# A change to a kernel

A Trainium2 kernel in Tile. Each change is traced through the code before it is run; then its result is given, and at the end why.

## The inputs

From the reference program:

~~~python
D_MODEL = 1024
BATCH = 1
SEQ = 256
DEPTH = 1
ATT_HEAD_DIM = 64
ATT_HEADS = 8
ATT_GROUPS = ((128, 1), (512, 4), (2048, 16))
N_ATT_GROUPS = 3
ATT_QK_WIDTH = N_ATT_GROUPS * ATT_HEADS * ATT_HEAD_DIM
ATT_OUT_WIDTH = ATT_HEADS * ATT_HEAD_DIM
ATT_BLOCK = 128
NEG_INF = -1e30
HG_HEADS = 8
HG_EXPAND = 128
HG_WIDTH = HG_HEADS * HG_EXPAND
HG_HEAD_V = HG_WIDTH // HG_HEADS
HG_CHUNK = 32
RMS_EPS = 1e-6
SPLIT_SIZES = (ATT_QK_WIDTH,) * 3 + (HG_WIDTH,) * 4 + (D_MODEL,) * 2
N_IN = 3 * ATT_QK_WIDTH + 4 * HG_WIDTH + 2 * D_MODEL
N_EXPERTS = 64
TOP_K = 8
N_EXPERT_GROUPS = 8
TOPK_GROUPS = 4
EXPERT_FF = 256
SHARED_FF = 256
ROUTED_SCALE = 2.5
MOE_BLOCK = 512
PLE_DIM = 256
LN_EPS = 1e-5
DEEPNORM_ALPHA = (2.0 * DEPTH) ** 0.25
DEEPNORM_BETA = (8.0 * DEPTH) ** -0.25
kernel_name = 'hybrid_dilated_attn_hgrn2_moe_block'
~~~

The reference program's inputs, by name, type and shape:

~~~text
x: float32 [1, 256, 1024]
p: float32 [1, 1, 256, 256]
w_in: float32 [1, 1024, 10752]
hgrn_lb_logits: float32 [2, 1024]
hgrn_norm_w: float32 [1, 1024]
w_branch_att: float32 [1, 512, 1024]
w_branch_hgrn: float32 [1, 1024, 1024]
w_out: float32 [1, 1024, 1024]
ln1_w: float32 [1, 1024]
ln1_b: float32 [1, 1024]
router_w: float32 [1, 1024, 64]
router_bias: float32 [1, 64]
expert_w_gate: float32 [1, 64, 1024, 256]
expert_w_up: float32 [1, 64, 1024, 256]
expert_w_down: float32 [1, 64, 256, 1024]
shared_w_gate: float32 [1, 1024, 256]
shared_w_up: float32 [1, 1024, 256]
shared_w_down: float32 [1, 256, 1024]
ple_gate_w: float32 [1, 1024, 1024]
ple_proj_w: float32 [1, 256, 1024]
ln2_w: float32 [1, 1024]
ln2_b: float32 [1, 1024]
~~~

## The kernel

This version passes the check below. Parts that the changes do not touch are left out, as marked.

~~~python
from collections import deque
from contextlib import ExitStack
from itertools import count
import numpy as np
import concourse.bass as bass
import concourse.tile as tile
from concourse import mybir
from concourse._compat import with_exitstack
F32 = mybir.dt.float32
F32R = mybir.dt.float32r
I32 = mybir.dt.int32
AF = mybir.ActivationFunctionType
OP = mybir.AluOpType
PSUM = bass.MemoryType.PSUM
S = 256
D = 1024
KT = D // 128
AH = 8
NE = 64
SLOTS = 64
ALPHA = 2.0 ** 0.25
LN_EPS = 1e-5
RMS_EPS = 1e-6
BIG = 3.0e38
NO_SLOT = 1024.0
PIN, PE_FIXED, HALVES = 4, True, 15
SB = 3
WARM, YB, TB, W2 = 8, 2, 2, 3
SHARED_AT = 11
ROUTER_SPLIT = 4
SLOW, EMB_AT = ((0, 1), (0, 1, 2)), 5
X_MUL, Q0 = 1, 1
X_AT, C_AT = 0, 0
RING_A, RING_B, RING_C, RING_X, QUADS, STOP = 9, 6, 2, 2, 16, ""
ATT_CHUNKS, V_CHUNKS, I_CHUNKS, G_CHUNKS, HG_CHUNKS, MERGE_CHUNKS = 12, 6, 4, 4, 8, 8
C_ID, C_TRI, C_IOTA, C_W = 0, 128, 256, 320
def by_parity(ap):
    return ap.rearrange("p (a c) -> p c a", c=2)
def parity_order(ap):
    return ap.rearrange("p (c a) -> p c a", c=2)
@with_exitstack
def tile_block(ctx: ExitStack, tc: tile.TileContext, a, out: bass.AP):
    nc = tc.nc
    act, dve, pool, pe = nc.scalar, nc.vector, nc.gpsimd, nc.tensor
    CP = AF.Copy
    const = ctx.enter_context(tc.tile_pool(name="const", bufs=1))
    free = deque()
    def add_slots(pl, n, back=0):
        for _ in range(n):
            free.insert(back if back else len(free), (pl, n))
    def add_ring(n, side, name, back=0):
        add_slots(ctx.enter_context(tc.tile_pool(name=name, bufs=1, side=side, reuse_waits="tile")), n, back)
    def slot(dt=F32):
        pl, n = free[0]
        free.rotate(-1)
        return pl.tile([128, 2048], dt, name="raw", tag="raw", bufs=n)
    def load(dst, src, ordered=False):
        ins = nc.sync.dma_start(dst, src)
        if ordered:
            tc.keep_in_program_order(ins)
    def raw(src, w=2048, parts=1, ordered=False):
        t = slot()
        for n in range(parts):
            c = slice(w * n // parts, w * (n + 1) // parts)
            load(t[:, c], src[:, c], ordered)
        return t
    add_ring(RING_A, "left", "ring_a")
    px0 = ctx.enter_context(tc.tile_pool(name="ringx", bufs=1))
    fixed = {"pe": False}
    def pinned(ins):
        if fixed["pe"]:
            tc.keep_in_program_order(ins)
    def mm(o, l, r, start=True, stop=True):
        pinned(pe.matmul(o, l, r, start=start, stop=stop))
    def transpose(o, t):
        pinned(pe.transpose(o, t, ident))
    ple = ExitStack()
    ptg = ple.enter_context(tc.tile_pool(name="ptg", bufs=1))
    t1 = ExitStack()
    p1 = t1.enter_context(tc.tile_pool(name="p1", bufs=1))
    ppj = t1.enter_context(tc.tile_pool(name="ppj", bufs=2, space=PSUM))
    def split(pl, src, n, tag, bufs, lo_engine=None):
        hi = pl.tile([128, n], F32R, name=tag + "h", tag=tag + "h", bufs=bufs)
        lo = pl.tile([128, n], F32R, name=tag + "l", tag=tag + "l", bufs=bufs)
        act.activation(hi, src, CP)
        (lo_engine or dve).tensor_sub(lo, src, hi.bitcast(F32))
        return hi, lo
    def pieces(src, n, *engine):
        r = [split(p1, src[:, c:c + 512], 512, "w", WB, *engine) for c in range(0, n, 512)]
        return [p[0] for p in r], [p[1] for p in r]
    ph = ExitStack()
    pm = ph.enter_context(tc.tile_pool(name="pm", bufs=1, space=PSUM, reuse_waits="tile"))
    pvs = ExitStack()
    pv = pvs.enter_context(tc.tile_pool(name="pv", bufs=1, side="right", reuse_waits="tile"))
    patt = ExitStack()
    pa = patt.enter_context(tc.tile_pool(name="pa", bufs=1, side="right", reuse_waits="tile"))
    xr, first = slot(), slot()
    xhi, xlo = (px0.tile([128, 2048], F32R, name=n, tag="raw", bufs=RING_X).rearrange("p (k t) -> p k t", k=KT)
# ... lines 99 to 105 left out
    zero = pa.tile([128, 128], F32, name="zero")
    dve.memset(zero, 0.0)
    idle = pm.tile([128, 128], F32, name="idle", tag="y", bufs=1)
    for _ in range(WARM):
        mm(idle, zero, zero)
    cst = const.tile([128, C_W], F32, name="cst")
    dist = pa.tile([128, 2, 512], F32, name="dist")
# ... lines 113 to 117 left out
    def token_major(chunks, evac, spare=False):
        ps = [pm.tile([128, 512], F32, name="pj", tag="s", bufs=SB) if spare else
              ppj.tile([128, 512], F32, name="pj", tag="pj") for _ in range(2)]
        for half in range(2):
# ... lines 122 to 133 left out
    WB = 6
    order = {"parity": False}
    def tok(i, kt):
        if order["parity"]:
            return [by_parity(x[:, kt, :])[:, i] for x in (xhi, xlo)]
        return [x[:, kt, 128 * i:128 * i + 128] for x in (xhi, xlo)]
    def transposed(chunk, engines=(None, None)):
        ps = ppj.tile([128, 2, S], F32, name="pj", tag="pj")
        for b in range(2):
            hi, lo = pieces(chunk[:, 1024 * b:1024 * b + 1024], 1024, engines[b])
            project(ps[:, b], hi, lo, xhi, xlo, KT)
        return ps
    def project(o, whi, wlo, vhi, vlo, nk):
        for kt in range(nk):
            p, ws = kt // 4, slice(128 * (kt % 4), 128 * (kt % 4) + 128)
            mm(o, whi[p][:, ws], vhi[:, kt], start=kt == 0, stop=False)
            mm(o, whi[p][:, ws], vlo[:, kt], start=False, stop=False)
            mm(o, wlo[p][:, ws], vhi[:, kt], start=False, stop=kt == nk - 1)
    win = a["win"]
    nchunk = [0]
    def next_win():
        t = raw(win[nchunk[0]], parts=4 if nchunk[0] == 1 else 1) if nchunk[0] else first
        nchunk[0] += 1
        return t
    yatt_hi = p1.tile([128, 4, S], F32R, name="yatt_hi")
    yatt_lo = p1.tile([128, 4, S], F32R, name="yatt_lo")
    vt = pa.tile([128, 2, 1536], F32, name="vt")
    order["parity"] = True
    for g in range(3):
        def ev(i, ps, g=g):
            if i:
                dve.tensor_copy(vt[:, i, 512 * g:512 * g + 512], ps)
            else:
                act.activation(vt[:, i, 512 * g:512 * g + 512], ps, CP)
# ... lines 168 to 172 left out
    def qk_pair():
        r = []
        for g in range(3):
            ps = transposed(next_win())
            q = pa.tile([128, S], F32, name=f"q{g}", bufs=2)
            k = pa.tile([128, S], F32, name=f"k{g}", bufs=2)
            act.activation(parity_order(q), by_parity(ps[:, 0]), CP, scale=0.125)
            dve.tensor_copy(parity_order(k), by_parity(ps[:, 1]))
            r.append((q, k))
        return r
    def attention(hp, qk):
        yp = pm.tile([128, S], F32, name="yp", tag="y", bufs=1)
        heads = [slice(64 * hh, 64 * hh + 64) for hh in range(2)]
        for i in range(2):
            qs = slice(128 * i, 128 * i + 128)
            scs, pTs = [], []
            for hh in range(2):
                scs.append(pm.tile([128, 512], F32, name="sc", tag="s", bufs=SB))
# ... lines 191 to 194 left out
            for hh in range(2):
                bias = pa.tile([128, 512], F32, name="bias", bufs=2)
                pool.tensor_scalar(bias, dist[:, i], 2.0 ** -(2 * hp + hh + 1), None, op0=OP.mult)
                st = pa.tile([128, 4], F32, name="st", bufs=4)
                pr = pa.tile([128, 512], F32, name="pr", bufs=2)
# ... lines 200 to 205 left out
                pt = pm.tile([128, 4, 128], F32, name="pt", tag="p", bufs=5 - SB)
                for b in range(4):
                    pe.transpose(pt[:, b], pr[:, 128 * b:128 * b + 128], ident)
                pT = pa.tile([128, 4, 128], F32, name="pT", bufs=3)
# ... lines 210 to 223 left out
    vi = pv.tile([128, 2, D], F32, name="vi")
    gs = pv.tile([128, 2, D], F32, name="gs")
    def values(dst, cols):
        for c in cols:
            def ev(i, ps, c=c, dst=dst):
                cs = slice(512 * c, 512 * c + 512)
                th = pv.tile([128, 512], F32, name="th", bufs=1)
                act.activation(th, ps, AF.Tanh, scale=0.5)
                dve.scalar_tensor_tensor(dst[:, i, cs], th, 1.0, ps, op0=OP.add, op1=OP.mult)
            token_major([next_win(), next_win()], ev)
    values(vi, (0, 1))
    patt.close()
    yhg_hi = p1.tile([128, AH, S], F32R, name="yhg_hi")
    yhg_lo = p1.tile([128, AH, S], F32R, name="yhg_lo")
    phg = ExitStack()
    pg = phg.enter_context(tc.tile_pool(name="pg", bufs=1, side="right", reuse_waits="tile"))
    lbl = pg.tile([128, 2, AH], F32, name="lbl")
    load(lbl, a["lbt"])
    gain = pg.tile([128, AH], F32, name="gain")
    load(gain, a["gain"])
    dve.tensor_scalar(gain, gain, 0.5, None, op0=OP.mult)
    lm = pg.tile([128, AH], F32, name="lm")
    le = pg.tile([128, 2, AH], F32, name="le")
    coef = pg.tile([128, 5, AH], F32, name="coef")
# ... lines 248 to 259 left out
    for b in range(2):
        d1.append(pg.tile([128, S], F32, name=f"d1{b}"))
        kt_.append(pg.tile([128, 4 * 128 + 4 * S], F32, name=f"kt{b}"))
        am.append(pg.tile([128, 384], F32, name=f"am{b}"))
# ... lines 264 to 266 left out
    amask = pg.tile([128, 384], I32, name="amask")
    nc.gpsimd.dma_start(amask, a["amask"])
    def rsqrt(pl, y, v, n):
        t = pl.tile([128, n], F32, name="rt", tag="rt", bufs=2)
        dve.tensor_scalar(y.bitcast(I32), v.bitcast(I32), 1, None, op0=OP.logical_shift_right)
        dve.tensor_scalar(y.bitcast(I32), y.bitcast(I32), -1.0, 1597463007.0, op0=OP.mult, op1=OP.add)
        for _ in range(3):
            dve.tensor_mul(t, y, y)
            dve.scalar_tensor_tensor(t, t, -0.5, v, op0=OP.mult, op1=OP.mult)
            dve.scalar_tensor_tensor(y, t, 1.5, y, op0=OP.add, op1=OP.mult)
    def hgrn(h, og, ss):
        ps = transposed(next_win(), (pool, None))
        b = h % 2
        w = {n: pg.tile([128, S], F32, name=n, bufs=2) for n in ("ht", "hf", "hk", "hp", "hr", "hq")}
# ... lines 281 to 291 left out
        K = [kb[:, 128 * c:128 * c + 128] if c < 4 else kb[:, 256 * c - 512:256 * c - 256] for c in range(8)]
        for c, st in ((0, 128), (4, S)):
# ... lines 294 to 300 left out
        ap = pm.tile([128, 384], F32, name="ap", tag="s", bufs=SB)
# ... lines 302 to 306 left out
        tp = pm.tile([128, 3, 128], F32, name="tp", tag="p", bufs=5 - SB)
        for j in range(3):
            pe.transpose(tp[:, j], am[b][:, 128 * j:128 * j + 128], ident)
        aT = pg.tile([128, 3, 128], F32, name="aT", bufs=2)
        act.activation(aT, tp, CP)
        op = pm.tile([128, 2, 128], F32, name="op", tag="s", bufs=SB)
# ... lines 313 to 318 left out
        for i in range(2):
            sq = pg.tile([128, 128], F32, name="sq", bufs=2)
            act.activation(sq, op[:, i], AF.Square, accum_out=ss[:, 2 * l + i:2 * l + i + 1])
    def hgrn_out(h0, og, ss):
        rs = pg.tile([128, 8], F32, name="rs", bufs=2)
        dve.tensor_scalar(ss, ss, 1.0 / 128, RMS_EPS, op0=OP.mult, op1=OP.add)
        rsqrt(pg, rs, ss, 8)
        for l in range(4):
# ... lines 327 to 330 left out
            yp = pm.tile([128, S], F32, name="yp", tag="y", bufs=1)
# ... lines 332 to 336 left out
    def gates():
        gp = transposed(next_win())
        t = ptg.tile([128, 2, S], F32, name="tg", bufs=4)
        act.activation(t, gp, AF.Tanh, scale=0.5)
        return t
    tgs = []
    for h0 in (0, 4):
        og = pg.tile([128, 4, 2, 128], F32, name="og", bufs=1)
        ss = pg.tile([128, 8], F32, name="ss", bufs=2)
# ... lines 346 to 355 left out
    px = ctx.enter_context(tc.tile_pool(name="px", bufs=1, side="right", reuse_waits="tile"))
    pxx = ctx.enter_context(tc.tile_pool(name="pxx", bufs=1, side="right", reuse_waits="tile"))
    x1 = pxx.tile([128, 2 * D], F32, name="x1", tag="raw", bufs=1).rearrange("p (i d) -> p i d", i=2)
# ... lines 359 to 361 left out
    pb = pme.enter_context(tc.tile_pool(name="pb", bufs=1, reuse_waits="tile"))
    pmx = pme.enter_context(tc.tile_pool(name="pmx", bufs=1, space=PSUM, reuse_waits="tile"))
    warm = px.tile([128, 1], F32, name="warm")
    mix = [[pmx.tile([128, 512], F32, name=f"mix{i}{f}") for f in range(2)] for i in range(2)]
    wo = None
    for j in range(8):
        wab = raw(a["wab"][j], 1536)
        tg = tgs.pop(0)
        ah = pmx.tile([128, 2, S], F32, name="ah", bufs=2)
# ... lines 371 to 377 left out
        mh = pb.tile([128, S], F32R, name="mh", bufs=2)
        ml = pb.tile([128, S], F32R, name="ml", bufs=2)
# ... lines 380 to 391 left out
        if j < 4:
            tgs.append(gates())
        if j == 3:
            add_slots(px0, RING_X)
            act.activation(warm, tgs[-1][:, 0, 0:1], AF.Sigmoid)
    rw, lnw = slot(), slot().rearrange("p (n d) -> p n d", n=2)
    wr, rb = rw[:, 0:KT * NE], rw[:, KT * NE:KT * NE + NE]
    load(wr, a["router"])
    load(rb, bcast(a["rbias"], NE))
    load(lnw[:, 0], bcast(a["ln1w"], D))
    load(lnw[:, 1], bcast(a["ln1b"], D))
    junk = rw[:, 1024:2048]
    st = px.tile([128, 5, 2], F32, name="st1")
    for i in range(2):
        for f in range(2):
            c = slice(512 * f, 512 * f + 512)
            dve.scalar_tensor_tensor(x1[:, i, c], x1[:, i, c], ALPHA, mix[i][f], op0=OP.mult, op1=OP.add,
                                     accum_out=st[:, f, i:i + 1])
        dve.tensor_scalar(st[:, 2, i:i + 1], st[:, 0, i:i + 1], st[:, 1, i:i + 1], -1.0 / D, op0=OP.add, op1=OP.mult)
        act.activation(junk, x1[:, i], AF.Square, bias=st[:, 2, i:i + 1], accum_out=st[:, 3, i:i + 1])
        for f in range(2):
            c = slice(512 * f, 512 * f + 512)
            dve.scalar_tensor_tensor(x1[:, i, c], x1[:, i, c], st[:, 2, i:i + 1], lnw[:, 0, c],
                                     op0=OP.add, op1=OP.mult)
    dve.tensor_scalar(st[:, 3], st[:, 3], 1.0 / D, LN_EPS, op0=OP.mult, op1=OP.add)
    rsqrt(px, st[:, 4], st[:, 3], 2)
    for f in range(2):
        for i in range(2):
            c = slice(512 * f, 512 * f + 512)
            dve.scalar_tensor_tensor(x1[:, i, c], x1[:, i, c], st[:, 4, i:i + 1], lnw[:, 1, c],
                                     op0=OP.mult, op1=OP.add)
    pT = raw(a["pt"].rearrange("p k t -> p (k t)"), 512)[:, :512]
    phi, plo = split(p1, pT, 512, "w", WB, pool)
    pw = raw(a["plep"])
    pws = [pieces(pw[:, 1024 * kt:1024 * kt + 1024], 1024, pool) for kt in range(2)]
    emb = [[None, None], [None, None]]
    for f in range(2):
        if f:
            ps = [pmx.tile([128, 512], F32, name="ah", bufs=2) for _ in range(2)]
        else:
            ps = [ppj.tile([128, 512], F32, name="pj", tag="pj") for _ in range(2)]
        for i in range(2):
# ... lines 434 to 439 left out
            emb[i][f] = ptg.tile([128, 512], F32, name="tg", bufs=4)
# ... lines 441 to 447 left out
    rounds = px.tile([128, 1], I32, name="rounds")
    posm = px.tile([128, 2, NE], F32, name="posm")
    gates2 = px.tile([128, 2, NE, 2], F32R, name="gates2")
    pacc = ctx.enter_context(tc.tile_pool(name="pacc", bufs=1, space=PSUM, reuse_waits="tile"))
    t2 = ExitStack()
    pm2 = t2.enter_context(tc.tile_pool(name="pm2", bufs=1, space=PSUM, reuse_waits="tile"))
    def bank(tag, shape=(128, 512)):
        return pm2.tile(list(shape), F32, name=tag, tag=tag, bufs=2)
    def acc_bank(shape=(128, 512)):
        return pacc.tile(list(shape), F32, name="acc", tag="acc", bufs=4)
    px2 = ctx.enter_context(tc.tile_pool(name="px2", bufs=1, side="right", reuse_waits="tile"))
    xh = px2.tile([128, 2, D], F32R, name="xh")
    xl = px2.tile([128, 2, D], F32R, name="xl")
    bd = ExitStack()
    pbd = bd.enter_context(tc.tile_pool(name="pbd", bufs=1, reuse_waits="tile"))
    def dense(chunks, evac, ps, slow):
        kt = 0
        for r, n in chunks:
            for k in range(n):
                whi, wlo = split(pbd, r[:, 512 * k:512 * k + 512], 512, "w2", W2, pool if kt in slow else None)
                for i in range(2):
                    ts = slice(128 * i, 128 * i + 128)
                    mm(ps[i], x1h[:, kt, ts], whi, start=kt == 0, stop=False)
                    mm(ps[i], x1l[:, kt, ts], whi, start=False, stop=False)
                    mm(ps[i], x1h[:, kt, ts], wlo, start=False, stop=kt == KT - 1)
                kt += 1
                if kt == KT:
                    for i in range(2):
                        evac(i, ps[i])
                yield
    fixed["pe"] = PE_FIXED
    late = tc.keep_in_program_order
    x1h = pbd.tile([128, KT, S], F32R, name="x1h")
    one = px2.tile([128, 128], F32R, name="one")
    act.activation(one, ident, CP)
    wrh, wrl = split(pbd, wr, KT * NE, "w2", W2, pool)
    x1l = pbd.tile([128, KT, S], F32R, name="x1l")
    for k2 in range(4):
        ps = acc_bank((128, 2, S))
        for k in range(2):
            kt = 2 * k2 + k
            for i in range(2):
                transpose(ps[:, k, 128 * i:128 * i + 128], x1[:, i, 128 * kt:128 * kt + 128])
        ks = slice(2 * k2, 2 * k2 + 2)
        act.activation(x1h[:, ks], ps, CP)
        dve.tensor_sub(x1l[:, ks], ps, x1h[:, ks].bitcast(F32))
    for i in range(2):
        late(act.activation(xh[:, i], x1[:, i], CP))
        pool.tensor_sub(xl[:, i], x1[:, i], xh[:, i].bitcast(F32))
    add_slots(pxx, 1, X_AT)
    lg = bank("t")[:NE, :S]
    def ev_ple(f):
        def ev(i, ps):
            o = emb[i][f]
            act.activation(ps, ps, AF.Sigmoid)
            late(dve.tensor_mul(o, o, ps))
        return ev
    gated = [dense([(raw(a["pleg"][2 * f + n]), 4) for n in range(2)], ev_ple(f),
                   [acc_bank() if f else bank("g") for _ in range(2)], SLOW[f]) for f in range(2)]
    for kt in range(KT):
        if kt == ROUTER_SPLIT:
            next(gated[0])
        ws = slice(NE * kt, NE * kt + NE)
        mm(lg, wrh[:, ws], x1h[:, kt], start=kt == 0, stop=False)
        mm(lg, wrh[:, ws], x1l[:, kt], start=False, stop=False)
        mm(lg, wrl[:, ws], x1h[:, kt], start=False, stop=kt == KT - 1)
    lgs = pbd.tile([128, S], F32, name="lgs")[:NE]
    act.activation(lgs, lg, CP)
    tr = bank("t", (128, 2, NE))
    next(gated[0])
    for i in range(2):
        pinned(pe.transpose(tr[:, i], lgs[:, 128 * i:128 * i + 128], ident[:NE, :NE]))
    R = lambda n, *sh: pbd.tile([128, *sh], F32, name=n)
    sel = R("sel", 2, NE)
    gate = R("gate", 2, NE)
    act.activation(gate, tr, AF.Sigmoid)
    dve.tensor_add(sel, gate, rb[:, None, :].to_broadcast([128, 2, NE]))
    v = sel.rearrange("p i (g e) -> p (i g) e", e=8)
    hi, lo = v, None
    for w in (4, 2, 1):
        nh, nl = R(f"th{w}", 16, w), R(f"tl{w}", 16, w)
        dve.tensor_max(nh, hi[:, :, :w], hi[:, :, w:])
        dve.tensor_tensor(nl, hi[:, :, :w], hi[:, :, w:], op=OP.min)
        if lo is not None:
            m2 = R(f"tm{w}", 16, w)
            dve.tensor_max(m2, lo[:, :, :w], lo[:, :, w:])
            dve.tensor_max(nl, nl, m2)
        hi, lo = nh, nl
    gsc, gtop, grep = R("gsc", 2, 8), R("gtop", 2, 8), R("grep", 2, 8)
    dve.tensor_add(gsc.rearrange("p i g -> p (i g)")[:, :, None], hi, lo)
    for i in range(2):
        dve.max(gtop[:, i], gsc[:, i])
    dve.memset(gtop[:, :, 4:], BIG)
    for i in range(2):
        dve.match_replace(grep[:, i], gtop[:, i], gsc[:, i], 2 * -BIG / 2.5)
    dve.tensor_scalar(grep, grep, 2 * -BIG / 2.5, None, op0=OP.is_equal)
    em, top = R("em", 2, NE), R("top", 2, 8)
    dve.memset(em, -BIG)
    dve.copy_predicated(em.rearrange("p i (g e) -> p (i g) e", e=8),
                        grep.rearrange("p i g -> p (i g)").bitcast(I32)[:, :, None].to_broadcast([128, 16, 8]), v)
    for i in range(2):
        dve.max(top[:, i], em[:, i])
        dve.match_replace(em[:, i], top[:, i], em[:, i], BIG)
    dve.tensor_scalar(em, em, BIG, None, op0=OP.is_equal)
    den, rden = R("den", 2), R("rden", 2)
    dve.tensor_mul(gate, gate, em)
    dve.reduce_sum(den, gate, axis=mybir.AxisListType.X)
    dve.reciprocal(rden, den)
    for i in range(2):
        dve.tensor_scalar(gate[:, i], gate[:, i], rden[:, i:i + 1], 2.5, op0=OP.mult, op1=OP.mult)
    act.activation(gates2[:, :, :, 0], gate, CP)
    dve.tensor_sub(gates2[:, :, :, 1], gate, gates2[:, :, :, 0].bitcast(F32))
    ones = R("ones", 1)
    pool.memset(ones, 1.0)
    ones = ones.to_broadcast([128, 128])
    pos = bank("t", (128, 3, NE))
    for _ in gated[0]:
        pass
    tri = cst[:, C_TRI:C_TRI + 128]
    mm(pos[:, 0], tri, em[:, 0])
    mm(pos[:, 1], ones, em[:, 0], stop=False)
    mm(pos[:, 1], tri, em[:, 1], start=False)
    mm(pos[:, 2], ones, em[:, 0], stop=False)
    mm(pos[:, 2], ones, em[:, 1], start=False)
    dve.scalar_tensor_tensor(posm, pos[:, 0:2], -NO_SLOT, em, op0=OP.add, op1=OP.mult)
    dve.tensor_scalar(posm, posm, NO_SLOT, None, op0=OP.add)
    cnt = R("cnt", 1)
    dve.reduce_max(cnt, pos[:, 2], axis=mybir.AxisListType.X)
    dve.tensor_scalar(cnt, cnt, float(SLOTS - 1), None, op0=OP.add)
    dve.tensor_copy(rounds, cnt)
    dve.tensor_scalar(rounds, rounds, 6, None, op0=OP.logical_shift_right)
    acc = [[None, None], [None, None]]
    def add_emb(f):
        for i in range(2):
            hi, lo = (pbd.tile([128, 512], F32R, name=n, tag=n, bufs=W2) for n in ("w2h", "w2l"))
            act.activation(hi, emb[i][f], CP)
            late(dve.tensor_sub(lo, emb[i][f], hi.bitcast(F32)))
            acc[i][f] = acc_bank()
            for n, part in enumerate((hi, lo)):
                mm(acc[i][f], one, part, start=n == 0, stop=False)
    for _ in range(EMB_AT):
        next(gated[1])
    add_emb(0)
    for _ in gated[1]:
        pass
    fixed["pe"] = False
    add_emb(1)
    bd.close()
    ple.close()
    add_ring(RING_C, "left", "ring_c", C_AT)
    p2 = t2.enter_context(tc.tile_pool(name="p2", bufs=1, reuse_waits="tile"))
    p3, p4 = (t2.enter_context(tc.tile_pool(name=n, bufs=1, reuse_waits="tile")) for n in ("p3", "p4"))
    nxe = count()
    def new_xe(shape):
        pl, n = (p4, 2) if next(nxe) % 6 < 2 else (p3, 4)
        return pl.tile(shape, F32, name="xe", bufs=n)
    iota = cst[:, C_IOTA:C_IOTA + NE]
    def one_hot(pl, pos_of, n, by=pool):
        s = pl.tile([128, 2, 64 * n], F32R, name="sel1", bufs=2)
        for i in range(2):
            for e in range(n):
                by.tensor_scalar(s[:, i, 64 * e:64 * e + 64], iota, pos_of(i)[:, e:e + 1], None, op0=OP.is_equal)
        return s
    def gather(new, bk, s, n, xe):
        for k2 in range(4):
            xe.append(new([128, 2, 64 * n]))
            ps = bk("t", (128, 2, 64 * n))
            for k in range(2):
                kt = 2 * k2 + k
                ks = slice(128 * kt, 128 * kt + 128)
                for i in range(2):
                    mm(ps[:, k], xh[:, i, ks], s[:, i], start=i == 0, stop=False)
                    mm(ps[:, k], xl[:, i, ks], s[:, i], start=False, stop=i == 1)
            act.activation(xe[k2], ps, CP)
            yield
    def swiglu(pl, ps, tag, bufs):
        h = pl.tile([128, 256], F32, name=tag, bufs=bufs)
        act.activation(h, ps[:, 0:256], AF.Sigmoid)
        for n in range(2):
            dve.tensor_mul(h, h, ps[:, 256 * n:256 * n + 256])
        return h
    def experts(pl, bk, xe, off, s, gates, w, add, before=(), steps=(iter(()),) * 4):
        gu = bk("g")
        for kt in range(KT):
            for e in range(2):
                mm(gu[64 * e:64 * e + 64], xe[kt // 2][:, kt % 2, off + 64 * e:off + 64 * e + 64],
                   w[e][kt // 4][:, 512 * (kt % 4):512 * (kt % 4) + 512], start=kt == 0, stop=kt == KT - 1)
            if kt == 3:
                next(steps[0], None)
        h = swiglu(pl, gu, "h", 1)
        next(steps[1], None)
        tr = bk("t", (128, 260))
        for i in range(2):
            transpose(tr[:, 128 * i:128 * i + 128], s[:, i, off:off + 128].bitcast(F32))
        for i in range(2):
            mm(tr[:, 256:260], s[:, i, off:off + 128], gates(i).rearrange("p e n -> p (e n)"), start=i == 0, stop=i == 1)
        sT = pl.tile([128, S], F32R, name="sT", bufs=TB)
        act.activation(sT, tr[:, 0:256], CP)
        gsl = pl.tile([128, 1], F32, name="gsl", bufs=3)
        for e in range(2):
            dve.reduce_sum(gsl[64 * e:64 * e + 64], tr[64 * e:64 * e + 64, 256 + 2 * e:258 + 2 * e],
                           axis=mybir.AxisListType.X)
        for _ in before:
            pass
        tr = bk("t", (128, 2, 128))
        for ft in range(2):
            transpose(tr[:, ft], h[:, 128 * ft:128 * ft + 128])
        hT = pl.tile([128, 2, 128], F32, name="hT", bufs=1)
        dve.tensor_copy(hT, tr)
        next(steps[2], None)
        parts = []
        for f in range(2):
            y = bk("g")
            for ft in range(2):
                for e in range(2):
                    mm(y[64 * e:64 * e + 64], hT[:, ft, 64 * e:64 * e + 64],
                       w[e][2][:, 1024 * f + 512 * ft:1024 * f + 512 * ft + 512], start=ft == 0, stop=ft == 1)
            yh = pl.tile([128, 512], F32R, name="yh", bufs=YB)
            yl = pl.tile([128, 512], F32R, name="yl", bufs=YB)
            act.activation(yh, y, CP, scale=gsl)
            dve.scalar_tensor_tensor(yl, y, gsl, yh.bitcast(F32), op0=OP.mult, op1=OP.subtract)
            parts.append((yh, yl))
        def scatter(f):
            for i in range(2):
                add(i, f, sT[:, 128 * i:128 * i + 128], parts[f])
                yield
        next(steps[3], None)
        for _ in scatter(0):
            pass
        return scatter(1)
    def shared(pl):
        gu = [raw(a["shgu"][n], ordered=True) for n in range(2)]
        dn = raw(a["shd"], ordered=True)
        keep = slot(F32R)
        xT = [slot(F32R).rearrange("p (k t) -> p k t", k=KT) for _ in range(2)]
        hth, htl, rest = (keep[:, c:c + 512] for c in (0, 512, 1024))
        ah, al = rest[:, 0:128], rest[:, 128:256]
        act.activation(ah, ident, CP, scale=ALPHA)
        dve.scalar_tensor_tensor(al, ident, ALPHA, ah.bitcast(F32), op0=OP.mult, op1=OP.subtract)
        for i in range(2):
            for f in range(2):
                for l, r in ((ah, xh), (ah, xl), (al, xh)):
                    mm(acc[i][f], l, r[:, i, 512 * f:512 * f + 512], start=False, stop=False)
        def split_into(hi, lo, c):
            act.activation(hi, c, CP)
            dve.tensor_sub(lo, c, hi.bitcast(F32))
        def splits(chunks):
            t = None
            for n, c in enumerate(chunks):
                if n % 2 == 0:
                    t = slot(F32R)
                hi, lo = (t[:, 512 * k:512 * k + 512] for k in (2 * (n % 2), 2 * (n % 2) + 1))
                split_into(hi, lo, c)
                yield hi, lo
        for x, t in zip((xh, xl), xT):
            for k2 in range(4):
                ps = bank("t", (128, 2, S))
                for k in range(2):
                    kt = 2 * k2 + k
                    for i in range(2):
                        transpose(ps[:, k, 128 * i:128 * i + 128], x[:, i, 128 * kt:128 * kt + 128].bitcast(F32))
                if k2 % 2:
                    act.activation(t[:, 2 * k2:2 * k2 + 2], ps, CP)
                else:
                    dve.tensor_copy(t[:, 2 * k2:2 * k2 + 2], ps)
        ps = [bank("g") for _ in range(2)]
        for kt, (whi, wlo) in enumerate(splits([r[:, 512 * k:512 * k + 512] for r in gu for k in range(4)])):
            for i in range(2):
                hi, lo = (t[:, kt, 128 * i:128 * i + 128] for t in xT)
                mm(ps[i], hi, whi, start=kt == 0, stop=False)
                mm(ps[i], lo, whi, start=False, stop=False)
                mm(ps[i], hi, wlo, start=False, stop=kt == KT - 1)
        hs = [swiglu(pl, ps[i], "h", 1) for i in range(1)]
        yield
        hT = bank("t", (128, 2, S))
        for i in range(2):
            if i:
                hs.append(swiglu(pl, ps[i], "h", 1))
            for ft in range(2):
                transpose(hT[:, ft, 128 * i:128 * i + 128], hs[i][:, 128 * ft:128 * ft + 128])
        split_into(hth, htl, hT.rearrange("p f t -> p (f t)"))
        ws = splits([dn[:, 512 * k:512 * k + 512] for k in range(4)])
        for f in range(2):
            yield
            for ft in range(2):
                whi, wlo = next(ws)
                for i in range(2):
                    c = slice(256 * ft + 128 * i, 256 * ft + 128 * i + 128)
                    for l, r in ((hth, whi), (htl, whi), (hth, wlo)):
                        mm(acc[i][f], l[:, c], r, start=False, stop=False)
    stats = px.tile([128, 2, 2, 6], F32, name="stats")
    def quad(q):
        s, xe = one_hot(px2, lambda i: posm[:, i, 4 * q:4 * q + 4], 4, pool if q else dve), []
        return s, xe, gather(new_xe, bank, s, 4, xe)
    def norm_weights(rows, lw):
        for r in range(4):
            ps = bank("t")
            mm(ps, ident[:4, r:r + 1].to_broadcast([4, 128]), rows)
            act.activation(lw[:, r // 2, 512 * (r % 2):512 * (r % 2) + 512], ps, CP)
            yield
    s, xe, steps = quad(0)
    for _ in steps:
        pass
    rest, none = (), iter(())
    fixed["pe"] = PE_FIXED
    for q in range(QUADS):
        if q + 1 < QUADS:
            nxt, xnxt, steps = quad(q + 1)
            fill = (none, steps, steps, none), (none, steps, steps, none)
        else:
            rows, lw = slot()[:4, :512], slot().rearrange("p (n d) -> p n d", n=2)
            for n, v in enumerate(("ln2w", "ln2b")):
                load(rows[2 * n:2 * n + 2], a[v].rearrange("(r f) -> r f", r=2), True)
            fill = (norm_weights(rows, lw),) * 4, (none,) * 4
        for pr in range(2):
            e0 = 4 * q + 2 * pr
            if q == SHARED_AT and pr == 0:
                sh = shared(p2)
                for _ in rest:
                    pass
                rest = ()
                next(sh)
                chained = (next(sh) for _ in (next(steps, None),))
                fill = (sh, steps, chained, sh), fill[1]
            w = [[], []]
            for n in range(3):
# ... lines 774 to 776 left out
                for part in range(parts):
                    for e in range(2):
                        c = slice(2048 * part // parts, 2048 * (part + 1) // parts)
                        load(w[e][n][:, c], a["exp"][3 * (e0 + e) + n][:, c], q >= PIN)
            def add(i, f, l, halves, last=e0 + 2 == NE):
                for n, r in enumerate(halves):
                    mm(acc[i][f], l, r, start=False, stop=last and n == 1)
                if last:
                    dve.bn_stats(stats[:, i, f], acc[i][f])
            rest = experts(p2, bank, xe, 128 * pr, s, lambda i: gates2[:, i, e0:e0 + 2], w, add, rest, fill[pr])
        s, xe = nxt, xnxt
    for _ in rest:
        pass
    fixed["pe"] = False
    t2.close()
    def last_norm(acc, stats, lw):
        with tc.tile_pool(name="pf", bufs=1, reuse_waits="tile") as pf:
            st = pf.tile([128, 2, 2], F32, name="st2")
            nm = pf.tile([128, 2], F32, name="nm2")
            rs = pf.tile([128, 2], F32, name="rs2")
            o = [[pf.tile([128, 512], F32, name=f"o{i}{f}") for f in range(2)] for i in range(2)]
# ... lines 798 to 808 left out
            def scaled(i, f, w, then):
                dve.scalar_tensor_tensor(o[i][f], o[i][f], rs[:, i:i + 1], lw[:, w, cols[f]], op0=OP.mult, op1=then)
# ... lines 811 to 821 left out
    pair_no = px.tile([128, 1], F32, name="pair_no")
    with tc.If(nr > 1):
# ... lines 824 to 828 left out
        with tc.For_i(1, nr, 1):
            dve.tensor_scalar(posm, posm, -float(SLOTS), None, op0=OP.add)
            dve.memset(pair_no, 0.0)
            with tc.For_i(0, 3 * NE, 6) as c0:
                with tc.tile_pool(name="po", bufs=1) as po, \
                        tc.tile_pool(name="pmo", bufs=1, space=PSUM, reuse_waits="tile") as pmo:
                    def obank(tag, shape=(128, 512)):
                        return pmo.tile(list(shape), F32, name=tag, tag=tag, bufs=2)
# ... lines 837 to 843 left out
                    mine = po.tile([128, 2, NE], F32, name="mine")
                    junk = po.tile([128, NE], F32, name="junk", bufs=2)
                    pp = po.tile([128, 2, 2], F32, name="pp")
                    gp = po.tile([128, 2, 2, 2], F32, name="gp")
                    gp2 = po.tile([128, 2, 2, 2], F32R, name="gp2")
# ... lines 849 to 859 left out
                    for _ in gather(lambda shape: po.tile(shape, F32, name="xe", bufs=4), obank, s, 2, xe):
                        pass
                    def add(i, f, l, halves):
                        ps = obank("t")
                        for n, r in enumerate(halves):
                            mm(ps, l, r, start=n == 0, stop=n == 1)
                        dve.tensor_add(total[i][f], total[i][f], ps)
# ... lines 867 to 874 left out
        last_norm(total, stats, lw)
def bcast(ap, n):
    return bass.AP(tensor=ap.tensor, offset=ap.offset, ap=[[0, 128], [1, n]])
def constants():
# ... lines 879 to 886 left out
        for k, lo, dil in ((t, 0, 1), (t[128 * i:128 * i + 128], 256, 4), (t[128 * i:128 * i + 128], 384, 16)):
# ... lines 888 to 895 left out
    kt = lambda w: w.reshape(-1, 128, w.shape[-1])
# ... lines 897 to 901 left out
    def two(c0, c1):
        return np.stack([w[:, :, c0:c0 + 128], w[:, :, c1:c1 + 128]]).transpose(2, 0, 1, 3).reshape(128, 2048)
    def halves(c):
        return [w[4 * f:4 * f + 4, :, c:c + 512].transpose(1, 0, 2).reshape(128, 2048) for f in range(2)]
# ... lines 906 to 911 left out
    q0, f0, i0, g0, a0, h0 = (4608 + 1024 * n for n in range(6))
# ... lines 913 to 938 left out
    gu = e[:, :2].reshape(NE, 2, 128, 4, 2, 256)
# ... lines 940 to 946 left out
def kernel(**inputs):
# ... lines 948 to 951 left out
    for name, v in layouts(inputs).items():
        v = np.ascontiguousarray(v)
        arrays[f"in_{name}_dram"] = v
        args[name] = nc.dram_tensor(f"in_{name}_dram", v.shape, mybir.dt.from_np(v.dtype), kind="ExternalInput").ap()
    out = nc.dram_tensor("out_0_dram", (S, D), F32, kind="ExternalOutput").ap()
# ... lines 957 to 961 left out
~~~

## The check

Each version is built for the chip and then run in the instruction-level simulator with its race detector on. The run must end, and the outputs must be finite and agree with the reference within bounds. A version can fail by a data race, a semaphore race, a deadlock, NaN or inf, wrong values, a read of memory that it has not written, or a refusal by the build. The simulator fills memory that was never written with NaN and refuses most reads of bytes that still belong to an earlier tile. Tile gives a tile its slot at its first write; tiles of one tag take their slots in the order in which the code first writes them, while other ready work may be reordered; a deadlock over slots is found when the kernel is built.

## Change 1, to the kernel above

~~~diff
--- before.py
+++ after.py
@@ -28,9 +28,10 @@
 WARM, YB, TB, W2 = 8, 2, 2, 3
 SHARED_AT = 11
 ROUTER_SPLIT = 4
-SLOW, EMB_AT = ((0, 1), (0, 1, 2)), 5
+SLOW, EMB_AT, GATHER_AT = ((0, 1), (0, 1, 2)), 4, (5, 6)
 X_MUL, Q0 = 1, 1
-X_AT, C_AT = 0, 0
+X_AT, C_AT = None, (None, -1)
+LN_POOL = ((1, 0), (1, 1))
 RING_A, RING_B, RING_C, RING_X, QUADS, STOP = 9, 6, 2, 2, 16, ""
 ATT_CHUNKS, V_CHUNKS, I_CHUNKS, G_CHUNKS, HG_CHUNKS, MERGE_CHUNKS = 12, 6, 4, 4, 8, 8
 C_ID, C_TRI, C_IOTA, C_W = 0, 128, 256, 320
@@ -45,11 +46,11 @@
     CP = AF.Copy
     const = ctx.enter_context(tc.tile_pool(name="const", bufs=1))
     free = deque()
-    def add_slots(pl, n, back=0):
+    def add_slots(pl, n, at=None):
         for _ in range(n):
-            free.insert(back if back else len(free), (pl, n))
-    def add_ring(n, side, name, back=0):
-        add_slots(ctx.enter_context(tc.tile_pool(name=name, bufs=1, side=side, reuse_waits="tile")), n, back)
+            free.insert(len(free) if at is None else at, (pl, n))
+    def add_ring(n, side, name, at=None):
+        add_slots(ctx.enter_context(tc.tile_pool(name=name, bufs=1, side=side, reuse_waits="tile")), n, at)
     def slot(dt=F32):
         pl, n = free[0]
         free.rotate(-1)
@@ -394,13 +395,13 @@
         if j == 3:
             add_slots(px0, RING_X)
             act.activation(warm, tgs[-1][:, 0, 0:1], AF.Sigmoid)
+    pw = raw(a["plep"])
     rw, lnw = slot(), slot().rearrange("p (n d) -> p n d", n=2)
-    wr, rb = rw[:, 0:KT * NE], rw[:, KT * NE:KT * NE + NE]
+    pT, wr, junk = rw[:, 0:512], rw[:, 512:512 + KT * NE], rw[:, 1024:2048]
+    load(pT, a["pt"].rearrange("p k t -> p (k t)"))
     load(wr, a["router"])
-    load(rb, bcast(a["rbias"], NE))
     load(lnw[:, 0], bcast(a["ln1w"], D))
     load(lnw[:, 1], bcast(a["ln1b"], D))
-    junk = rw[:, 1024:2048]
     st = px.tile([128, 5, 2], F32, name="st1")
     for i in range(2):
         for f in range(2):
@@ -411,8 +412,12 @@
         act.activation(junk, x1[:, i], AF.Square, bias=st[:, 2, i:i + 1], accum_out=st[:, 3, i:i + 1])
         for f in range(2):
             c = slice(512 * f, 512 * f + 512)
-            dve.scalar_tensor_tensor(x1[:, i, c], x1[:, i, c], st[:, 2, i:i + 1], lnw[:, 0, c],
-                                     op0=OP.add, op1=OP.mult)
+            if (i, f) in LN_POOL:
+                act.activation(x1[:, i, c], x1[:, i, c], AF.Identity, bias=st[:, 2, i:i + 1])
+                pool.tensor_mul(x1[:, i, c], x1[:, i, c], lnw[:, 0, c])
+            else:
+                dve.scalar_tensor_tensor(x1[:, i, c], x1[:, i, c], st[:, 2, i:i + 1], lnw[:, 0, c],
+                                         op0=OP.add, op1=OP.mult)
     dve.tensor_scalar(st[:, 3], st[:, 3], 1.0 / D, LN_EPS, op0=OP.mult, op1=OP.add)
     rsqrt(px, st[:, 4], st[:, 3], 2)
     for f in range(2):
@@ -420,9 +425,7 @@
             c = slice(512 * f, 512 * f + 512)
             dve.scalar_tensor_tensor(x1[:, i, c], x1[:, i, c], st[:, 4, i:i + 1], lnw[:, 1, c],
                                      op0=OP.mult, op1=OP.add)
-    pT = raw(a["pt"].rearrange("p k t -> p (k t)"), 512)[:, :512]
     phi, plo = split(p1, pT, 512, "w", WB, pool)
-    pw = raw(a["plep"])
     pws = [pieces(pw[:, 1024 * kt:1024 * kt + 1024], 1024, pool) for kt in range(2)]
     emb = [[None, None], [None, None]]
     for f in range(2):
@@ -458,6 +461,16 @@
     px2 = ctx.enter_context(tc.tile_pool(name="px2", bufs=1, side="right", reuse_waits="tile"))
     xh = px2.tile([128, 2, D], F32R, name="xh")
     xl = px2.tile([128, 2, D], F32R, name="xl")
+    scratch = [px2.tile([128, 512], F32, name="xs", bufs=2) for _ in range(2)]
+    used = [0, 0]
+    def R(half, *shape):
+        n = int(np.prod(shape))
+        r = scratch[half][:, used[half]:used[half] + n]
+        used[half] += n
+        return r.rearrange("p (a b) -> p a b", a=shape[0]) if len(shape) == 2 else r
+    sel, gate, em = (R(1, 2, NE) for _ in range(3))
+    rb, ones = R(1, NE), R(1, 1)
+    load(rb, bcast(a["rbias"], NE))
     bd = ExitStack()
     pbd = bd.enter_context(tc.tile_pool(name="pbd", bufs=1, reuse_waits="tile"))
     def dense(chunks, evac, ps, slow):
@@ -491,9 +504,13 @@
         ks = slice(2 * k2, 2 * k2 + 2)
         act.activation(x1h[:, ks], ps, CP)
         dve.tensor_sub(x1l[:, ks], ps, x1h[:, ks].bitcast(F32))
-    for i in range(2):
-        late(act.activation(xh[:, i], x1[:, i], CP))
-        pool.tensor_sub(xl[:, i], x1[:, i], xh[:, i].bitcast(F32))
+    for f in range(2):
+        for i in range(2):
+            c = slice(512 * f, 512 * f + 512)
+            xs = act.activation(xh[:, i, c], x1[:, i, c], CP)
+            if f:
+                late(xs)
+            (dve if i and f else pool).tensor_sub(xl[:, i, c], x1[:, i, c], xh[:, i, c].bitcast(F32))
     add_slots(pxx, 1, X_AT)
     lg = bank("t")[:NE, :S]
     def ev_ple(f):
@@ -511,29 +528,26 @@
         mm(lg, wrh[:, ws], x1h[:, kt], start=kt == 0, stop=False)
         mm(lg, wrh[:, ws], x1l[:, kt], start=False, stop=False)
         mm(lg, wrl[:, ws], x1h[:, kt], start=False, stop=kt == KT - 1)
-    lgs = pbd.tile([128, S], F32, name="lgs")[:NE]
+    lgs = scratch[0][:NE, :S]
     act.activation(lgs, lg, CP)
     tr = bank("t", (128, 2, NE))
     next(gated[0])
     for i in range(2):
         pinned(pe.transpose(tr[:, i], lgs[:, 128 * i:128 * i + 128], ident[:NE, :NE]))
-    R = lambda n, *sh: pbd.tile([128, *sh], F32, name=n)
-    sel = R("sel", 2, NE)
-    gate = R("gate", 2, NE)
     act.activation(gate, tr, AF.Sigmoid)
     dve.tensor_add(sel, gate, rb[:, None, :].to_broadcast([128, 2, NE]))
     v = sel.rearrange("p i (g e) -> p (i g) e", e=8)
     hi, lo = v, None
     for w in (4, 2, 1):
-        nh, nl = R(f"th{w}", 16, w), R(f"tl{w}", 16, w)
+        nh, nl = R(0, 16, w), R(0, 16, w)
         dve.tensor_max(nh, hi[:, :, :w], hi[:, :, w:])
         dve.tensor_tensor(nl, hi[:, :, :w], hi[:, :, w:], op=OP.min)
         if lo is not None:
-            m2 = R(f"tm{w}", 16, w)
+            m2 = R(0, 16, w)
             dve.tensor_max(m2, lo[:, :, :w], lo[:, :, w:])
             dve.tensor_max(nl, nl, m2)
         hi, lo = nh, nl
-    gsc, gtop, grep = R("gsc", 2, 8), R("gtop", 2, 8), R("grep", 2, 8)
+    gsc, gtop, grep = (R(0, 2, 8) for _ in range(3))
     dve.tensor_add(gsc.rearrange("p i g -> p (i g)")[:, :, None], hi, lo)
     for i in range(2):
         dve.max(gtop[:, i], gsc[:, i])
@@ -541,7 +555,7 @@
     for i in range(2):
         dve.match_replace(grep[:, i], gtop[:, i], gsc[:, i], 2 * -BIG / 2.5)
     dve.tensor_scalar(grep, grep, 2 * -BIG / 2.5, None, op0=OP.is_equal)
-    em, top = R("em", 2, NE), R("top", 2, 8)
+    top = R(0, 2, 8)
     dve.memset(em, -BIG)
     dve.copy_predicated(em.rearrange("p i (g e) -> p (i g) e", e=8),
                         grep.rearrange("p i g -> p (i g)").bitcast(I32)[:, :, None].to_broadcast([128, 16, 8]), v)
@@ -549,7 +563,7 @@
         dve.max(top[:, i], em[:, i])
         dve.match_replace(em[:, i], top[:, i], em[:, i], BIG)
     dve.tensor_scalar(em, em, BIG, None, op0=OP.is_equal)
-    den, rden = R("den", 2), R("rden", 2)
+    den, rden = R(0, 2), R(0, 2)
     dve.tensor_mul(gate, gate, em)
     dve.reduce_sum(den, gate, axis=mybir.AxisListType.X)
     dve.reciprocal(rden, den)
@@ -557,7 +571,6 @@
         dve.tensor_scalar(gate[:, i], gate[:, i], rden[:, i:i + 1], 2.5, op0=OP.mult, op1=OP.mult)
     act.activation(gates2[:, :, :, 0], gate, CP)
     dve.tensor_sub(gates2[:, :, :, 1], gate, gates2[:, :, :, 0].bitcast(F32))
-    ones = R("ones", 1)
     pool.memset(ones, 1.0)
     ones = ones.to_broadcast([128, 128])
     pos = bank("t", (128, 3, NE))
@@ -571,36 +584,11 @@
     mm(pos[:, 2], ones, em[:, 1], start=False)
     dve.scalar_tensor_tensor(posm, pos[:, 0:2], -NO_SLOT, em, op0=OP.add, op1=OP.mult)
     dve.tensor_scalar(posm, posm, NO_SLOT, None, op0=OP.add)
-    cnt = R("cnt", 1)
+    cnt = R(0, 1)
     dve.reduce_max(cnt, pos[:, 2], axis=mybir.AxisListType.X)
     dve.tensor_scalar(cnt, cnt, float(SLOTS - 1), None, op0=OP.add)
     dve.tensor_copy(rounds, cnt)
     dve.tensor_scalar(rounds, rounds, 6, None, op0=OP.logical_shift_right)
-    acc = [[None, None], [None, None]]
-    def add_emb(f):
-        for i in range(2):
-            hi, lo = (pbd.tile([128, 512], F32R, name=n, tag=n, bufs=W2) for n in ("w2h", "w2l"))
-            act.activation(hi, emb[i][f], CP)
-            late(dve.tensor_sub(lo, emb[i][f], hi.bitcast(F32)))
-            acc[i][f] = acc_bank()
-            for n, part in enumerate((hi, lo)):
-                mm(acc[i][f], one, part, start=n == 0, stop=False)
-    for _ in range(EMB_AT):
-        next(gated[1])
-    add_emb(0)
-    for _ in gated[1]:
-        pass
-    fixed["pe"] = False
-    add_emb(1)
-    bd.close()
-    ple.close()
-    add_ring(RING_C, "left", "ring_c", C_AT)
-    p2 = t2.enter_context(tc.tile_pool(name="p2", bufs=1, reuse_waits="tile"))
-    p3, p4 = (t2.enter_context(tc.tile_pool(name=n, bufs=1, reuse_waits="tile")) for n in ("p3", "p4"))
-    nxe = count()
-    def new_xe(shape):
-        pl, n = (p4, 2) if next(nxe) % 6 < 2 else (p3, 4)
-        return pl.tile(shape, F32, name="xe", bufs=n)
     iota = cst[:, C_IOTA:C_IOTA + NE]
     def one_hot(pl, pos_of, n, by=pool):
         s = pl.tile([128, 2, 64 * n], F32R, name="sel1", bufs=2)
@@ -620,21 +608,54 @@
                     mm(ps[:, k], xl[:, i, ks], s[:, i], start=False, stop=i == 1)
             act.activation(xe[k2], ps, CP)
             yield
-    def swiglu(pl, ps, tag, bufs):
-        h = pl.tile([128, 256], F32, name=tag, bufs=bufs)
+    nxe = count()
+    def new_xe(shape):
+        if next(nxe) % 6 < 2:
+            return px2.tile(shape, F32, name="xe", tag="xs", bufs=2)
+        return p3.tile(shape, F32, name="xe", bufs=4)
+    def quad(q):
+        s, xe = one_hot(px2, lambda i: posm[:, i, 4 * q:4 * q + 4], 4, pool if q else dve), []
+        return s, xe, gather(new_xe, bank, s, 4, xe)
+    s, xe, steps = quad(0)
+    acc = [[None, None], [None, None]]
+    def add_emb(f):
+        for i in range(2):
+            hi, lo = (pbd.tile([128, 512], F32R, name=n, tag=n, bufs=W2) for n in ("w2h", "w2l"))
+            act.activation(hi, emb[i][f], CP)
+            late(dve.tensor_sub(lo, emb[i][f], hi.bitcast(F32)))
+            acc[i][f] = acc_bank()
+            for n, part in enumerate((hi, lo)):
+                mm(acc[i][f], one, part, start=n == 0, stop=False)
+    for kt in range(KT):
+        next(gated[1])
+        if kt == EMB_AT:
+            add_emb(0)
+        if kt in GATHER_AT:
+            next(steps)
+    fixed["pe"] = False
+    add_emb(1)
+    bd.close()
+    ple.close()
+    for n in range(RING_C):
+        add_ring(1, "left", f"ring_c{n}", C_AT[n])
+    p2 = t2.enter_context(tc.tile_pool(name="p2", bufs=1, reuse_waits="tile"))
+    p3 = t2.enter_context(tc.tile_pool(name="p3", bufs=1, reuse_waits="tile"))
+    def swiglu(h, ps):
         act.activation(h, ps[:, 0:256], AF.Sigmoid)
         for n in range(2):
             dve.tensor_mul(h, h, ps[:, 256 * n:256 * n + 256])
-        return h
-    def experts(pl, bk, xe, off, s, gates, w, add, before=(), steps=(iter(()),) * 4):
+    def experts(pl, bk, xe, off, s, gates, w, add, before=(), steps=(iter(()),) * 4, loose=False):
         gu = bk("g")
         for kt in range(KT):
+            if loose and kt in (0, 4):
+                fixed["pe"] = kt == 4
             for e in range(2):
                 mm(gu[64 * e:64 * e + 64], xe[kt // 2][:, kt % 2, off + 64 * e:off + 64 * e + 64],
                    w[e][kt // 4][:, 512 * (kt % 4):512 * (kt % 4) + 512], start=kt == 0, stop=kt == KT - 1)
             if kt == 3:
                 next(steps[0], None)
-        h = swiglu(pl, gu, "h", 1)
+        h = pl.tile([128, 256], F32, name="h", bufs=1)
+        swiglu(h, gu)
         next(steps[1], None)
         tr = bk("t", (128, 260))
         for i in range(2):
@@ -675,19 +696,19 @@
         for _ in scatter(0):
             pass
         return scatter(1)
-    def shared(pl):
-        gu = [raw(a["shgu"][n], ordered=True) for n in range(2)]
-        dn = raw(a["shd"], ordered=True)
+    def shared():
         keep = slot(F32R)
-        xT = [slot(F32R).rearrange("p (k t) -> p k t", k=KT) for _ in range(2)]
-        hth, htl, rest = (keep[:, c:c + 512] for c in (0, 512, 1024))
-        ah, al = rest[:, 0:128], rest[:, 128:256]
+        ah, al = keep[:, 0:128], keep[:, 128:256]
         act.activation(ah, ident, CP, scale=ALPHA)
         dve.scalar_tensor_tensor(al, ident, ALPHA, ah.bitcast(F32), op0=OP.mult, op1=OP.subtract)
         for i in range(2):
             for f in range(2):
                 for l, r in ((ah, xh), (ah, xl), (al, xh)):
                     mm(acc[i][f], l, r[:, i, 512 * f:512 * f + 512], start=False, stop=False)
+                yield
+        keep = slot(F32R)
+        hth, htl = keep[:, 0:512], keep[:, 512:1024]
+        xT = [slot(F32R).rearrange("p (k t) -> p k t", k=KT) for _ in range(2)]
         def split_into(hi, lo, c):
             act.activation(hi, c, CP)
             dve.tensor_sub(lo, c, hi.bitcast(F32))
@@ -710,6 +731,9 @@
                     act.activation(t[:, 2 * k2:2 * k2 + 2], ps, CP)
                 else:
                     dve.tensor_copy(t[:, 2 * k2:2 * k2 + 2], ps)
+                yield
+        gu = [raw(a["shgu"][n], ordered=True) for n in range(2)]
+        dn = raw(a["shd"], ordered=True)
         ps = [bank("g") for _ in range(2)]
         for kt, (whi, wlo) in enumerate(splits([r[:, 512 * k:512 * k + 512] for r in gu for k in range(4)])):
             for i in range(2):
@@ -717,14 +741,14 @@
                 mm(ps[i], hi, whi, start=kt == 0, stop=False)
                 mm(ps[i], lo, whi, start=False, stop=False)
                 mm(ps[i], hi, wlo, start=False, stop=kt == KT - 1)
-        hs = [swiglu(pl, ps[i], "h", 1) for i in range(1)]
+        hs = slot().rearrange("p (i c) -> p i c", i=2)
+        for i in range(2):
+            swiglu(hs[:, i, 0:256], ps[i])
         yield
         hT = bank("t", (128, 2, S))
         for i in range(2):
-            if i:
-                hs.append(swiglu(pl, ps[i], "h", 1))
             for ft in range(2):
-                transpose(hT[:, ft, 128 * i:128 * i + 128], hs[i][:, 128 * ft:128 * ft + 128])
+                transpose(hT[:, ft, 128 * i:128 * i + 128], hs[:, i, 128 * ft:128 * ft + 128])
         split_into(hth, htl, hT.rearrange("p f t -> p (f t)"))
         ws = splits([dn[:, 512 * k:512 * k + 512] for k in range(4)])
         for f in range(2):
@@ -736,24 +760,26 @@
                     for l, r in ((hth, whi), (htl, whi), (hth, wlo)):
                         mm(acc[i][f], l[:, c], r, start=False, stop=False)
     stats = px.tile([128, 2, 2, 6], F32, name="stats")
-    def quad(q):
-        s, xe = one_hot(px2, lambda i: posm[:, i, 4 * q:4 * q + 4], 4, pool if q else dve), []
-        return s, xe, gather(new_xe, bank, s, 4, xe)
     def norm_weights(rows, lw):
         for r in range(4):
             ps = bank("t")
             mm(ps, ident[:4, r:r + 1].to_broadcast([4, 128]), rows)
             act.activation(lw[:, r // 2, 512 * (r % 2):512 * (r % 2) + 512], ps, CP)
             yield
-    s, xe, steps = quad(0)
-    for _ in steps:
-        pass
     rest, none = (), iter(())
     fixed["pe"] = PE_FIXED
     for q in range(QUADS):
         if q + 1 < QUADS:
+            first = steps
             nxt, xnxt, steps = quad(q + 1)
             fill = (none, steps, steps, none), (none, steps, steps, none)
+            if q == SHARED_AT - 2:
+                sh = shared()
+                fill = ((sh, steps, steps, sh),) * 2
+            if q == SHARED_AT - 1:
+                fill = ((zip(sh, sh), steps, steps, zip(sh, sh)),) * 2
+            if q == 0:
+                fill = ((list(first) for _ in (0,)), *fill[0][1:]), fill[1]
         else:
             rows, lw = slot()[:4, :512], slot().rearrange("p (n d) -> p n d", n=2)
             for n, v in enumerate(("ln2w", "ln2b")):
@@ -762,7 +788,6 @@
         for pr in range(2):
             e0 = 4 * q + 2 * pr
             if q == SHARED_AT and pr == 0:
-                sh = shared(p2)
                 for _ in rest:
                     pass
                 rest = ()
@@ -783,7 +808,7 @@
                     mm(acc[i][f], l, r, start=False, stop=last and n == 1)
                 if last:
                     dve.bn_stats(stats[:, i, f], acc[i][f])
-            rest = experts(p2, bank, xe, 128 * pr, s, lambda i: gates2[:, i, e0:e0 + 2], w, add, rest, fill[pr])
+            rest = experts(p2, bank, xe, 128 * pr, s, lambda i: gates2[:, i, e0:e0 + 2], w, add, rest, fill[pr], e0 == 0)
         s, xe = nxt, xnxt
     for _ in rest:
         pass
~~~

### Trace

1. The hunks, in order.
 - Constants: `EMB_AT` 5 to 4, `GATHER_AT = (5, 6)`, `X_AT` None, `C_AT` `(None, -1)`, `LN_POOL`.
 - `add_slots`/`add_ring`: insertion index `at`.
 - Loads: `pw` moves before `rw`; `pT`, `wr`, `junk` share `rw`; `rb` leaves it.
 - First norm: two quarters go to ACT plus Pool.
 - px2: two `xs` tiles of [128,512], carved by `R`; `rb` is loaded there.
 - `xh`/`xl` are made per half; router temporaries move from pbd to `R`.
 - `quad(0)` moves before the second dense pass; p4 goes, and its `xe` tiles take tag `xs`.
 - ring_c becomes two pools of one slot.
 - `swiglu` takes its output; `experts` gains `loose`.
 - `shared` starts at q = 9, with more yields and `hs` in a ring slot.

2. Does `R` run past 512 columns? Half 1: `sel`, `gate`, `em` 384, `rb` to 448, `ones` to 449. Half 0: w=4 gives 128, w=2 adds 96 (224), w=1 adds 48 (272), `gsc`, `gtop`, `grep` 48 (320), `top` 336, `den`, `rden` 340, `cnt` 341. Both fit.

3. `lgs = scratch[0][:NE, :S]` overlaps the first `R(0, ...)` pieces, columns 0 to 255. Could `nh` overwrite it before its read? `nh` derives from `sel`, `gate` and `tr`, and `tr` is written by both transposes of `lgs`, so the data chain orders it; the overlap is inside one tile, which Tile tracks too. Every piece is written before it is read: `rb` by DMA, `ones` by memset, `em` by memset, `gtop` by `dve.max` before its partial memset.

4. `new_xe` sends counts 0 and 1 of each six to tag `xs`. Tile names serve as tags here (`emb` shares `tg` by name alone), so the scratch tiles and `xe` share two 2 KiB slots. Are the scratch tiles dead in program order before the first `xe` write? The last uses are the `pos` matmuls and `posm` for half 1 and `tensor_copy(rounds, cnt)` for half 0. All precede `s, xe, steps = quad(0)`, and the first `next(steps)` comes at kt = 5. No cycle.

5. The `xe` ring by hand. Quad 0: counts 0, 1 in `xs`, 2, 3 in p3. Quad 1: 4, 5 in p3, then 6, 7 in `xs`. Counts 6, 7 come in q=0, pr=1 at `steps[1]` and `steps[2]`, after that pair's `gu` has read `xe[0]` and `xe[1]`. Quad 2: 8 to 11 all in p3; 8, 9 replace 2, 3, and 10, 11 replace 4, 5 after the pr=1 `gu` of quad 1. Feasible.

6. `p3` is assigned after `new_xe` is defined. Counts 2 and 3, the first to read it, run in `list(first)`, inside q=0's `experts`. There `xe[0]`, `xe[1]` serve kt 0 to 3; `next(steps[0], None)` at kt=3 appends `xe[2]`, `xe[3]` before kt=4. The generator expression sees `first` as quad 0's generator, still unchanged. The older `first` in `next_win` is only needed for chunk 0.

7. `loose` unpins `gu` for kt 0 to 3 and the two late gathers. Could a `start` clear another group? e=0 and e=1 write partitions 0-63 and 64-127. The Trainium skill's PSUM page says that `first_mm` clears a bank per 32-partition quadrant written, so these are separate; matmuls over the same partitions stay ordered by Tile's write dependence. `fixed["pe"]` is True again at kt=4.

8. The dense loop: `gated[1]` yields exactly 8 times, evaluating `evac` before the eighth yield, so eight `next` calls finish it. `add_emb(0)` still follows the fifth. Acc banks: four for transposes, then two for `gated[1]`, two for f=0; f=1 takes the two released after `evac`. Bank `t` runs `lg`, `tr`, `pos`, gather 0, gather 1; gather 1 waits for the readers of `pos`, all earlier.

9. Yields of `shared`. q=9: `sh` at positions 0 and 3 of both pairs, 4 calls, matching the four (i, f) yields. q=10: four calls of `zip(sh, sh)`, 8 yields, matching 2 × 4 transposed banks. q=11: `next(sh)` reaches the yield after `hs`; kt=3 reaches f=0, `chained` f=1, and the last call ends, with default None. `steps` gets four calls in every quad but the last: at q=11 one at construction of `chained`, one in pr 0, two in pr 1.

10. Longest-held slot: the second `keep` (`hth`, `htl`). Slot calls after it, numbered from 0: `xT` 1-2, q=10 pr=1 weights 3-8, `gu` 9-10, `dn` 11, four split tiles 12-15, `hs` 16, weights 17-22, down splits 23-24. It is read until after 24. With 9+6+2+1+2 = 20 entries, call 20 returns to its pool. If that pool had one slot, a weight of q=11 would wait on work behind its own matmuls. Which pool is it?

11. At the ring_c addition the tail of the deque is `ring_c1`, `ring_c0` (indices 18, 19). The four `pleg` entries lie before them (14-17), pxx before those (13). The px0 pair lies further ahead by the calls after j=3: at least four `wab` plus `pw`, `rw`, `lnw`, so its last index is at most 5. Calls: 9 quads × 12 = 108; q=9 adds 12 and the first `keep`; q=10 pr=0 adds 6; the second `keep` is call 127, index 7. That is a ring_a or ring_b entry, with 9 or 6 slots. The neighbouring slots, `xT` and old weights, are dead by call 20, so it is served. This rests on the RING_B addition and three slots per expert, which are in left-out lines.

12. Other tiles of `shared`: `hs` lives 6 calls, `dn` 13, the first `keep` about 6, split tiles fewer. `lw` is call 195, index 15, also in a large ring. The overflow body's slot calls are left out.

13. Space. px2 grows by 4096 bytes. The left side in the expert phase loses p4, 4096, so the sum there is the same as before. Dense phase, left side above ring_a, px0 and const: ptg 8192 plus pbd 12288 + 16384 = 36864. Expert phase, same base: ring_c 16384, p2 1024+2048+96+1024+8192 = 12384, p3 8192, together 36960. The dense phase is therefore 96 bytes below a total that already fitted. In the overflow loop, `po` replaces p2 and p3 (20576 bytes): `mine`, `junk` 1024, small tiles 96, `xe` 4096, expert tiles 12384, one-hot 2048 if it is allocated there, sum 19648. Left-out lines could add something there.

14. First norm: `AF.Identity` with bias gives x minus mean, then Pool multiplies by `lnw[:, 0]`, both in SBUF, legal for Pool. `junk`'s Square reads `x1[:, i]` before the in-place write; Tile orders that. The ScalarE page lists identity among cheap fillers of every set, so no missing table entry. `rw` regions 0-511, 512-1023, 1024-2047 are disjoint.

15. `xh`/`xl`: all four quarters are written, each `xl` after its `xh`. `add_slots(pxx, ...)` still follows the last read of `x1`. `hs[:, i, 0:256]` is fully written by the Sigmoid before the in-place products.

16. No fault follows from the printed lines. The riskiest new access is the early `xe` write into the scratch slots; the placement of the `cnt`, `rounds` and `posm` lines before `quad(0)` closes it. The second `keep` is closed by index 7. Remaining doubt is space in the overflow loop and left-out slot calls. The forecast is a pass.

Verdict before the run: it passes the check (chance of passing: 80 in 100).

### Result

The version passed the check.

## Why change 1 passed

A near version deadlocked:

~~~text
DeadlockException: Deadlock detected!
Tile sel1_7359 (needed by I-7360, InstTensorScalarPtr from kernel.py::589) is waiting for a slot of tag 'sel1' (without tag= or offset=, a tile's tag is its name) of pool 'px2' (bufs=2); all of that tag's slots are held by sel1_6798, sel1_7035.
Tile raw_7107 (needed by I-7108, InstActivation from kernel.py::704) is waiting for a slot of tag 'raw' (without tag= or offset=, a tile's tag is its name) of pool 'ringx' (bufs=2); all of that tag's slots are held by raw_6780, raw_6781.
If the tiles on a line above must be live at the same time, raise bufs= for their tag or give some of them another tag.
[cut]
~~~

From that version to this one (the hunks that bear on the fault; 9 others are left out):

~~~diff
--- before.py
+++ after.py
@@ -700,4 +707,6 @@
                     mm(acc[i][f], l, r[:, i, 512 * f:512 * f + 512], start=False, stop=False)
                 yield
+        keep = slot(F32R)
+        hth, htl = keep[:, 0:512], keep[:, 512:1024]
         xT = [slot(F32R).rearrange("p (k t) -> p k t", k=KT) for _ in range(2)]
         def split_into(hi, lo, c):
@@ -767,6 +776,7 @@
             if q == SHARED_AT - 2:
                 sh = shared()
-            if SHARED_AT - 2 <= q < SHARED_AT:
-                fill = ((sh, steps, steps, zip(sh, sh)),) * 2
+                fill = ((sh, steps, steps, sh),) * 2
+            if q == SHARED_AT - 1:
+                fill = ((zip(sh, sh), steps, steps, zip(sh, sh)),) * 2
             if q == 0:
                 fill = ((list(first) for _ in (0,)), *fill[0][1:]), fill[1]
~~~

The riskiest place is the life of `xT`, measured in `slot` calls. The slot list holds 9 + 6 + 2 + 2 + 1 = 20 entries, so the twentieth call after a tile asks for that tile's entry again. This rule comes from `free.rotate(-1)`.

In the near version, `fill = ((sh, steps, steps, zip(sh, sh)),) * 2` reached `xT` at the end of q = 9. Counting the first `xT` as call 0, q = 10's weights are 2 to 13, `gu` 14 and 15, `dn` 16, and the gate/up split tiles 17 to 20. The fourth split tile therefore asked for 'ringx', whose two slots both held `xT`. Those matmuls read `xT` until kt = 7 and need that split tile for kt 6 and 7, which closes a cycle.

The ids agree: `raw_6780` and `raw_6781` come 18 before `sel1_6798`, which fits two `xT` tiles, two banks, ten instructions and four scatter matmuls. `raw_7107` counts out as the fourth split tile. The `sel1` line is likely a consequence.

Now `fill = ((sh, steps, steps, sh),) * 2` spends q = 9 on the four `acc` yields, and `zip(sh, sh)` starts `xT` in q = 10, pr = 0. The last gate/up split tile is 14 calls after the first `xT`.

On a chip. No chip run of this version is shown, and a pass in the simulator leaves that open.

The trace in hindsight. Steps 9 to 11 decided it: the yield count, the call list (`xT` 1-2, split tiles 12-15, weights 17-22) and the large ring under the second `keep`. 

Step 11 rested on left-out lines for three slots per expert and the RING_B addition. The near message's ids support 12 weight tiles per quad. Its index bound of "at most 5" also holds: the near version's `xT` calls, 121 and 122, put 'ringx' at 1 and 2.

Step 12 left the overflow body's slot calls open, and step 13 its space. The result shows that the build accepts both.

To carry over. When a generator that takes rotating ring slots is started earlier or its yields are redistributed, count the slot calls between each long-lived tile and its last reader. If the count reaches the number of entries, check which pool comes round again and whether it still has a slot that can be freed.
